# A change to a kernel

A Trainium2 kernel in raw Bass. Each change is traced through the code before it is run; then its result is given, and at the end why.

## The inputs

From the reference program:

~~~python
D_MODEL = 1024
BATCH = 1
SEQ = 512
DEPTH = 1
DEC_BATCH = 1
DEC_SEQ = 32
PAST_LEN = 128
CHUNK = 64
QBLOCK = 128
EPS = 1e-6
NEG_INF = -1e30
A_HEADS = 8
A_HEAD_DIM = 64
A_WIDTH = A_HEADS * A_HEAD_DIM
DECAY_LORA = 64
AAA_LORA = 64
GATE_LORA = 160
A_COLS = 3 * A_WIDTH + DECAY_LORA + AAA_LORA + GATE_LORA
GN_EPS = 64e-5
SPLIT_A = (A_WIDTH, 2 * A_WIDTH, 3 * A_WIDTH, 3 * A_WIDTH + DECAY_LORA,
           3 * A_WIDTH + DECAY_LORA + AAA_LORA)
B_HEADS = 4
B_HEAD_DIM = 64
B_VDIM = 2 * B_HEAD_DIM
B_QK_WIDTH = B_HEADS * 2 * B_HEAD_DIM
B_V_WIDTH = B_HEADS * B_VDIM
B_COLS = 2 * B_QK_WIDTH + B_V_WIDTH
GATE_COLS = 2 * D_MODEL
N_IN = A_COLS + B_COLS + GATE_COLS
SPLIT_IN = (A_COLS, A_COLS + B_QK_WIDTH, A_COLS + 2 * B_QK_WIDTH, A_COLS + B_COLS)
D_FF = ((8 * D_MODEL + 3 * 256 - 1) // (3 * 256)) * 256
kernel_name = 'rwkv7_diffattn_gated_streaming_encoder'
~~~

The reference program's inputs, by name, type and shape:

~~~text
x_prompt: float32 [1, 512, 1024]
x_sample: float32 [1, 32, 1024]
cache_k: float32 [1, 1, 128, 4, 2, 64]
cache_v: float32 [1, 1, 128, 4, 128]
state_wkv: float32 [1, 1, 8, 64, 64]
state_shift: float32 [1, 1, 1, 1824]
norm_mix_pre: float32 [1, 1024]
norm_mix_post: float32 [1, 1024]
norm_ffn_pre: float32 [1, 1024]
norm_ffn_post: float32 [1, 1024]
w_in: float32 [1, 1024, 5408]
b_gate: float32 [1, 2048]
rwkv_mu: float32 [1, 1824]
rwkv_w0: float32 [1, 512]
rwkv_w2: float32 [1, 64, 512]
rwkv_a0: float32 [1, 512]
rwkv_a2: float32 [1, 64, 512]
rwkv_g2: float32 [1, 160, 512]
rwkv_k_k: float32 [1, 512]
rwkv_k_a: float32 [1, 512]
rwkv_r_k: float32 [1, 8, 64]
rwkv_ln_w: float32 [1, 512]
rwkv_ln_b: float32 [1, 512]
diff_lq1: float32 [1, 64]
diff_lk1: float32 [1, 64]
diff_lq2: float32 [1, 64]
diff_lk2: float32 [1, 64]
diff_subln: float32 [1, 128]
w_out_a: float32 [1, 512, 1024]
w_out_b: float32 [1, 512, 1024]
w_o: float32 [1, 1024, 1024]
w_ffn_in: float32 [1, 1024, 5632]
w_ffn_out: float32 [1, 2816, 1024]
~~~

## The kernel

This version passes the check below. Parts that the changes do not touch are left out, as marked.

~~~python
import math
from contextlib import ExitStack
import numpy as np
import concourse.bass as bass
from concourse import mybir
ALU = mybir.AluOpType
ACT = mybir.ActivationFunctionType
AX = mybir.AxisListType
F32 = mybir.dt.float32
F32R = mybir.dt.float32r
P = 128
D = 1024
KT = D // P
SEQ, DEC, PAST = 512, 32, 128
TOK = SEQ + DEC
HALF = TOK // 2
J = TOK + 1
JS = SEQ + 1
CHUNK = 64
NCH = SEQ // CHUNK
EPS = 1e-6
NEG = -1e30
AH, AD = 8, 64
AW = AH * AD
CT = AW // P
GATE_LORA = 160
A_COLS = 3 * AW + 64 + 64 + GATE_LORA
GN_EPS = 64e-5
BH, BD_, BV = 4, 64, 128
BW = BH * BV
N_IN = A_COLS + 3 * BW + 2 * D
D_FF = ((8 * D + 3 * 256 - 1) // (3 * 256)) * 256
FT = D_FF // P
LAM_INIT = 0.8 - 0.6 * math.exp(0.0)
SCALE = BD_ ** -0.5
DECAY = math.exp(-0.5)
LEVELS = [2, 4, 8, 16]
B32 = 32
TILES = [(t * P, P) for t in range(SEQ // P)] + [(SEQ, DEC)]
NT = len(TILES)
SAMPLE = NT - 1
NC = 15
CCOL = [min(P * i, A_COLS - P) for i in range(NC)]
# ... lines 44 to 46 left out
PV_N = PV_BG + 2 * KT
K_ID, K_SC = 0, P
K_LS = K_SC + 2 * P
K_NM = K_LS + 2 * B32
K_I32 = K_NM + B32
K_BB = K_I32 + B32
K_ML = K_BB + 4
K_BD = K_ML + len(LEVELS) * 64
K_I64 = K_BD + P
K_SCAN = K_I64 + 64
K_N = K_SCAN + J
# ... lines 58 to 83 left out
C_ORDER = [CWA] + [CK + c for c in range(CT)] + [CG, CG2] + [b + c for c in range(CT) for b in (CR, CV)]
DENSE = [("c", i) for i in C_ORDER] + [("qkv", i) for i in range(12)]
# ... lines 86 to 89 left out
BLOCK = {d: n for n, d in enumerate(DENSE)}
DOWN_PARTS = [(0, 8), (8, 7), (15, 7)]
UNITS, SEGS = [], []
# ... lines 93 to 104 left out
UNIT_END = {u: max(n for n, s in enumerate(SEGS) if s[0] == u) + 1 for u in range(len(UNITS))}
BLOCK_END = {d: max(n for n, s in enumerate(SEGS) if s[1:] == d) + 1 for d in DENSE}
UNIT_OF = {}
# ... lines 108 to 112 left out
BY_TOKENS = -2
def nblocks(t):
    return TILES[t][1] // B32
def both(*step):
    return [("w", *step, g) for g in range(2)] if step[0] not in ("wm", "wd", "wt") else [(*step, g) for g in range(2)]
def invert_head(t):
    return both("sb0", t) + both("xi", t)
def invert_rows(t):
    rows = [both("wt", -1, t)]
    for lv in range(len(LEVELS)):
        rows += [both("wm", lv, t), both("wd", lv, t)]
        if lv + 1 < len(LEVELS) or nblocks(t) > 1:
            rows += [both("wt", lv, t)]
    if nblocks(t) > 1:
        rows += [both("wm", len(LEVELS), t), both("wd", len(LEVELS), t)]
    return rows
def state_rows(t):
    rows = [[s] for s in both("chain0", t)] + [both("q", t), both("ya", t) + both("yb", t)]
    return rows + ([[s] for s in both("chain1", t)] if t < SAMPLE else [])
def post_rows(t):
    return [[(st, t, g) for g in range(2)] for st in ("ymean", "yvar", "yrs")] + [[("yfin", t, g)] for g in range(2)]
def weave(main, *others):
    turns = [r for n in range(max(map(len, others), default=0)) for o in others for r in o[n:n + 1]]
    out = []
    for n, r in enumerate(main):
        out += r
        for x in turns[n * len(turns) // len(main):(n + 1) * len(turns) // len(main)]:
            out += x
    return out
def schedule():
    def dense(kind, i, part=0, parts=1):
        return ("dense", kind, i, part, parts)
    def skew(n, *stages):
        return [(st, i - k) for i in range(n + len(stages) - 1) for k, st in enumerate(stages) if 0 <= i - k < n]
    def first_pair(steps, blocks):
        halves = [("dense", *d, hf, BY_TOKENS) for hf in range(2) for d in blocks]
        return steps[:-2] + halves[:1] + steps[-2:-1] + halves[1:2] + steps[-1:] + halves[2:]
    def spread(n, places):
        return [(i + 1) * n // places - i * n // places for i in range(places)]
    s = first_pair(skew(NT, "normA", "normB"), [("c", i) for i in C_ORDER[:2]]) + [("params",)]
    beside = {
        2: [("shift", CWA), ("loraW",)],
        3: [("shift", CK)],
        4: [("shift", CK + 1), ("ksquare", 0)],
        5: [("shift", CK + 2), ("ksquare", 1), ("knorm", 0)],
        6: [("shift", CK + 3), ("ksquare", 2), ("knorm", 1)],
        7: [("shift", CG), ("ksquare", 3), ("knorm", 2)],
        8: [("shift", CG2), ("knorm", 3)],
        9: [("shift", CR), ("krsqrt",), ("loraG",)],
        10: [("shift", CV)],
        11: [("shift", CR + 1)],
        12: [("shift", CV + 1)],
        13: [("shift", CR + 2)],
        14: [("shift", CV + 2), ("rwA", 0)],
        15: [("shift", CR + 3), ("rwB", 0), ("rwA", 1)],
        16: [("shift", CV + 3)],
        17: [("rw2", 0), ("rwB", 1)],
        18: [("rwA", 2)],
        19: [("rw2", 1), ("rwB", 2)],
        20: [("rwA", 3)],
        21: [("rw2", 2), ("rwB", 3)],
        23: [("rw2", 3), ("shiftout",)],
    }
    for n in range(2, NC + 9):
        s += [dense(*DENSE[n])] + beside.get(n, [])
    s += [("ktok", 0), ("ktok", 1), dense("qkv", 9), ("ktok", 2), ("ktok", 3), dense("qkv", 10), ("ktok", 4), ("cache",)]
    s += [dense("qkv", 11)] + [("vtok", t) for t in range(NT)]
    pieces = [dense("gB", i, p, 4) for i in range(8) for p in range(4)]
    heads = [(t, h) for t in range(NT) for h in range(BH)]
    turns = spread(len(pieces), 3 * len(heads))
    def piece():
        n = turns.pop(0)
        out, pieces[:n] = pieces[:n], []
        return out
    s += [("attS", *heads[0]), ("attC", *heads[0]), ("attS", *heads[1])]
    sample = []
    for i, th in enumerate(heads):
        rows = [piece() + [("attP", *th)], piece()]
        if i + 1 < len(heads):
            rows[-1] += [("attC", *heads[i + 1])]
        if i + 2 < len(heads):
            rows[-1] += [("attS", *heads[i + 2])]
        rows += [piece() + [("attO", *th)]]
        if th[0] < SAMPLE:
            s += sum(rows, [])
        else:
            sample += rows
    fill = [dense("gA", i, p, 4) for i in range(8) for p in range(4)] + [dense("outB", i, p, 2) for i in range(8) for p in range(2)]
    def filler(n):
        out, fill[:n] = fill[:n], []
        return out
    first = invert_rows(0)
    scaled = [[("oA", t)] for t in range(SAMPLE)]
    s += [("oscale", 0)] + invert_head(0) + weave(sample, first[:-3], scaled)
    s += [("oscale", 1), ("oA", SAMPLE)]
    for t in range(NT):
        s += [("ofin", t)] + filler(1)
    s += weave([[("init0",)]] + first[-3:], [filler(1) for _ in range(3)])
    for t in range(NT):
        head = t < SAMPLE
        s += (both("sb0", t + 1) if head else []) + both("tok", t) + both("sk", t) + (both("xi", t + 1) if head else [])
        s += filler(1) + both("sb1", t) + both("gv", t) + both("wu", t) + filler(t == SAMPLE) + both("e", t) + filler(1)
        if t < SAMPLE:
            s += weave(invert_rows(t + 1), state_rows(t), post_rows(t - 1) if t else [], [filler(1) for _ in range(5)])
        else:
            s += weave(post_rows(t - 1), state_rows(t), [filler(1) for _ in range(4)])
        if t >= SAMPLE - 1:
            s += [("final", t, g) for g in range(2)]
        if t == SAMPLE - 1:
            s += [("init",)]
    for r in post_rows(SAMPLE):
        s += filler(1) + r
    s += filler(len(fill))
    s += [("ysplit", c) for c in range(CT)]
    s += [dense("outA", i) for i in range(8)]
    for r, kind in enumerate(("wo", "down")):
        for i in range(8):
            s += [dense(kind, i)] + ([("ztok", r, i - 1)] if i else [])
        s += [("ztok", r, 7), ("zS", r)]
        s += first_pair(skew(NT, "zA0", "zB", "zC"), [("ug", 0), ("uv", 0)]) + [("ffn",)] if r == 0 else [("zA1", t) for t in range(NT)]
    return s
SCHEDULE = schedule()
def fills(step):
    k = step[0]
    if k == "params":
        return ["pv"]
    if k in ("normB", "zC"):
        return ["n0", "n1"]
    if k == "cache":
        return ["ck"]
    if k in ("ktok", "vtok"):
        return [k[0]]
    if k == "attS":
        return ["s0", "s1"]
    if k == "attP":
        return ["pt"]
    if k in ("ofin", "attO"):
        return ["o"]
    if k == "shiftout":
        return ["s"]
    if k == "knorm":
        return ["q0", "q1"]
    if k == "rwA":
# ... lines 256 to 275 left out
SHIFT_AT = {c: n + 1 for n, c in enumerate(x[1] for x in SCHEDULE if x[0] == "shift")}
FILL = {}
for _s in SCHEDULE:
    for _f in fills(_s):
        FILL[(_s, _f)] = len(FILL)
XE = {}
for _s in SCHEDULE:
    if _s[:2] == ("w", "xi"):
        XE[(0, *_s[2:])] = len(XE) + 1
    elif _s[0] == "wd" and _s[1] < len(LEVELS) and (_s[1] + 1 < len(LEVELS) or nblocks(_s[2]) > 1):
        XE[(_s[1] + 1, *_s[2:])] = len(XE) + 1
def encoder_kernel(nc, i_, o_):
    ctx = ExitStack()
    phase2 = ExitStack()
    region = ExitStack()
    inner = ExitStack()
    def sb(name, shape, dt=F32, at=ctx):
        return at.enter_context(nc.sbuf_tensor(name, shape, dt))
    def sem(name):
        return ctx.enter_context(nc.semaphore(name))
    w_raw = sb("w_raw", [P, 2, D])
    w_hi = sb("w_hi", [P, 2, D], F32R)
    w_lo = sb("w_lo", [P, 2, D], F32R)
    gain = sb("gain", [P, D])
    pv = sb("pv", [P, PV_N])
    pvh = sb("pvh", [P, PV_N])
    ident = sb("ident", [P, P])
    ssq = sb("ssq", [P, NT])
    rms = sb("rms", [P, NT])
    rstd = sb("rstd", [P, NT])
    zsq = sb("zsq", [P, NT, KT])
    cst = sb("cst", [P, K_N], at=phase2)
    pv_rows = sb("pv_rows", [PV_N, P], at=phase2)
    oka = sb("oka", [P, CT], at=phase2)
    wa2 = sb("wa2", [P, AW], at=phase2)
    g2a = sb("g2a", [P, AW], at=phase2)
    g2b = sb("g2b", [P, AW], at=phase2)
    last = sb("last", [P, 2, NC], at=phase2)
    lastT = sb("lastT", [2 * NC, P], at=phase2)
    pend = sb("pend", [P, CT, NCH + 1], at=phase2)
    C = sb("C", [P, NC, J + 1], at=phase2)
    dtmp = sb("dtmp", [P, J], at=phase2)
    h_hi = sb("h_hi", [P, KT, TOK], F32R, at=region)
    h_lo = sb("h_lo", [P, KT, TOK], F32R, at=region)
    region.close()
    mb = sb("mb", [P, 8, TOK], at=phase2)
    ga = sb("ga", [P, 8, TOK], at=phase2)
    AR = sb("AR", [P, CT, 2, J], at=phase2)
    bonus = sb("bonus", [P, CT, J], at=phase2)
    mce = gain[:, 0:D // 2].rearrange("p (g b n) -> p g b n", g=2, b=4)
    xe = gain[:, D // 2:D].rearrange("p (g b n) -> p g b n", g=2, b=4)
    lt = wa2[:, :].rearrange("p (g h n) -> p g h n", g=2, h=4)
    sout = dtmp[:, 0:2 * 64].rearrange("p (k v) -> p k v", k=2)
    sio = C[:, CWA, 0:4 * P].rearrange("p (c k) -> p c k", c=CT)
    xs = sb("xs", [P, NT, D], at=region)
    xn = sb("xn", [P, 2, D], at=region)
    region.close()
    qkv = sb("qkv", [P, 12, TOK], at=region)
    vtok = sb("vtok", [P, NT, BW], at=region)
    ckT = sb("ckT", [P, BH, P], at=region)
    cv = sb("cv", [P, BW], at=region)
    kout = sb("kout", [P, 2, BW], at=region)
    ck_in = sb("ck_in", [P, BW], at=region)
    lamv = sb("lamv", [P, 5, BD_], at=region)
    sb("wkv_pad", [P, 448], at=region)
    probs = qkv[:, 8:12, :].rearrange("p a t -> p (a t)")[:, 0:4 * BW].rearrange("p (b n t) -> p b n t", b=2, n=2)
    region.close()
    o_hi = sb("o_hi", [P, BH, TOK], F32R, at=phase2)
    o_lo = sb("o_lo", [P, BH, TOK], F32R, at=phase2)
    gt = sb("gt", [P, 2, 4, 2 * P], at=phase2)
    rb = sb("rb", [P, 2, 4, P], at=phase2)
    xp = sb("xp", [P, 2, 4 * B32], at=phase2)
    xb = sb("xb", [P, 2, 4 * B32], at=phase2)
    xt = sb("xt", [P, 2, 4, B32], at=phase2)
    xe32 = sb("xe32", [P, 2, 2, 4 * B32], at=phase2)
    xte = sb("xte", [P, 2, 2, 4 * B32], at=phase2)
    tc = sb("tc", [P, 2, 2, B32], at=phase2)
    xt64 = sb("xt64", [P, 2, 4, P], at=phase2)
    ag = sb("ag", [P, 2, 4, 2, 64], at=phase2)
    wu = sb("wu", [P, 2, 4, 2, 64], at=phase2)
    lam2 = sb("lam2", [P, 4], at=phase2)
    nlam = sb("nlam", [P, 1], at=phase2)
    amax = sb("amax", [P, 4], at=phase2)
    asum = sb("asum", [P, 4], at=phase2)
    arec = sb("arec", [P, 4], at=phase2)
    ossq = sb("ossq", [P, NT * BH], at=phase2)
    orms = sb("orms", [P, NT * BH], at=phase2)
    orst = sb("orst", [P, NT * BH], at=phase2)
    subln = sb("subln", [P, BV], at=phase2)
    tmp = sb("tmp", [P, 9, J], at=region)
    region.close()
    gst = sb("gst", [P, 2, TOK], at=region)
    otok = sb("otok", [P, NT, BW], at=inner)
    pT = sb("pT", [P, 2, BW], at=inner)
    inner.close()
    tok = sb("tok", [P, 2, 3, 4, 64], at=inner)
    ebd = sb("ebd", [P, 2, 2, 2, P], at=inner)
    qT = sb("qT", [P, 2, 2, P], at=inner)
    mbd = sb("mbd", [P, 2, 2, 2, P], at=inner)
    inner.close()
    region.close()
    y_hi = sb("y_hi", [P, CT, TOK], F32R, at=region)
    y_lo = sb("y_lo", [P, CT, TOK], F32R, at=region)
    region.close()
    phase2.close()
    S = sb("S", [P, FT, 2, TOK], F32R)
    x1 = sb("x1", [P, NT, D])
    z = sb("z", [P, NT, D])
    zT = sb("zT", [P, TOK])
    gain2 = sb("gain2", [P, D])
    h2_hi = sb("h2_hi", [P, KT, TOK], F32R)
    h2_lo = sb("h2_lo", [P, KT, TOK], F32R)
    ftmp = z[:, :, :].rearrange("p t n -> p (t n)")
    f_t, f_s = ftmp[:, 0:TOK], ftmp[:, TOK:2 * TOK]
    gates = nc.dram_tensor("gates", [2 * KT, P, TOK], F32, kind="Internal").ap()
    dps = [ctx.enter_context(nc.psum_tensor(f"dense{i}", [P, 2, 512], F32)) for i in range(2)]
    side = [ctx.enter_context(nc.psum_tensor(f"side{i}", [P, 512], F32)) for i in range(4)]
    raw_loaded = [sem(f"raw_loaded{i}") for i in range(2)]
    hi_split, w_split = sem("hi_split"), sem("w_split")
    slot_ready = sem("slot_ready")
    seg_done = sem("seg_done")
    dense_read = [sem(f"dense_read{i}") for i in range(2)]
    filled = sem("filled")
    drained = [sem(f"drained{i}") for i in range(4)]
    vch, ach, gch = sem("vector_chain"), sem("scalar_chain"), sem("pool_chain")
    stored = sem("stored")
    kout_stored = [sem(f"kout_stored{i}") for i in range(2)]
    gate_stored = [sem(f"gate_stored{i}") for i in range(2)]
    names = """ident_loaded x_sq x_normed x_hi cst_loaded small_loaded att_loaded gain_loaded lam_prod lam_exp
# ... lines 405 to 410 left out
    def bank(step, f):
        return side[FILL[(step, f)] % 4]
    def open_bank(pe, step, f):
        n = FILL[(step, f)]
        if n >= 4:
            pe.wait_ge(drained[n % 4], n // 4)
        return side[n % 4]
    def full_bank(eng, step, f):
        n = FILL[(step, f)]
        eng.wait_ge(filled, n + 1)
        return side[n % 4]
    def drain_sem(step, f):
        return drained[FILL[(step, f)] % 4]
    def landed(eng, step, f):
        n = FILL[(step, f)]
        eng.wait_ge(drained[n % 4], n // 4 + 1)
    def block_full(eng, d):
        eng.wait_ge(seg_done, BLOCK_END[d])
        return dps[BLOCK[d] % 2]
    def block_sem(d):
        return dense_read[BLOCK[d] % 2]
    def block_landed(eng, d):
        eng.wait_ge(dense_read[BLOCK[d] % 2], BLOCK[d] // 2 + 1)
    class Chain:
        def __init__(self, eng, s):
            self.eng, self.s, self.count = eng, s, {}
        def __call__(self, ins):
            self.mark(ins, self.s, "")
        def mark(self, ins, s, name):
            self.count[name] = self.count.get(name, 0) + 1
            ins.then_inc(s, 1)
            self.eng.wait_ge(s, self.count[name])
    def x_rows(t):
        return i_["x_prompt"][0, t * P:(t + 1) * P, :] if t < SAMPLE else i_["x_sample"][0, :, :]
    def y_rows(t):
        return o_["y_prompt"][0, t * P:(t + 1) * P, :] if t < SAMPLE else o_["y_sample"][0, :, :]
# ... lines 447 to 451 left out
    w_fo = i_["w_ffn_out"][0].rearrange("(k p) n -> p k n", p=P)
    COL0 = {"qkv": A_COLS, "gB": A_COLS + 3 * BW + D, "gA": A_COLS + 3 * BW}
    block = ctx.enter_context(nc.Block())
    def state_landed(eng, t, ch, g):
        if ch:
            landed(eng, ("w", "chain0", t, g), "c")
        elif t == SAMPLE:
            landed(eng, ("init",), "s")
        elif t:
            landed(eng, ("w", "chain1", t - 1, g), "c")
        else:
            eng.wait_ge(s_["zeroed"], 1)
    def key_tiles(t):
        return [(kt * P, P) for kt in range(t + 1)] if t < SAMPLE else [(0, PAST), (PAST, DEC)]
    def chunks(t):
        return [(c, CHUNK) for c in range(2)] if t < SAMPLE else [(0, DEC)]
    def first(t):
        return TILES[t][0] if t < SAMPLE else JS
    N_SMALL, N_ATT = 16, 7
    @block.sync
    def _(sp):
        def rows(ap2, r0, n):
            sp.dma_start(pv_rows[r0:r0 + n, :], ap2).then_inc(s_["small_loaded"], 16)
        def load_parameters():
            sp.dma_start(cst[:, :], i_["cst"][:, :]).then_inc(s_["cst_loaded"], 16)
            for ap1, r0 in ((i_["state_shift"][0, 0, 0], PV_SHIFT), (i_["rwkv_mu"][0], PV_MU)):
                rows(ap1[0:14 * P].rearrange("(r c) -> r c", c=P), r0, 14)
                rows(ap1[A_COLS - P:A_COLS].rearrange("(r c) -> r c", c=P), r0 + 14, 1)
            for name, r0, n in (("rwkv_w0", PV_W0, 4), ("rwkv_a0", PV_A0, 4), ("rwkv_k_k", PV_KK, 4), ("rwkv_k_a", PV_KA, 4),
                                ("rwkv_ln_w", PV_LNW, 4), ("rwkv_ln_b", PV_LNB, 4), ("b_gate", PV_BG, 16)):
                rows(i_[name][0].rearrange("(r c) -> r c", c=P), r0, n)
            rows(i_["rwkv_r_k"][0].rearrange("(r a) c -> r (a c)", a=2), PV_RK, 4)
            sp.dma_start(wa2[0:64, :], i_["rwkv_w2"][0]).then_inc(s_["small_loaded"], 16)
            sp.dma_start(wa2[64:P, :], i_["rwkv_a2"][0]).then_inc(s_["small_loaded"], 16)
            sp.dma_start(g2a[:, :], i_["rwkv_g2"][0, 0:P, :]).then_inc(s_["small_loaded"], 16)
            sp.dma_start(g2b[G2P:P, :], i_["rwkv_g2"][0, P:GATE_LORA, :]).then_inc(s_["small_loaded"], 16)
            sp.dma_start(ck_in[:, :], i_["cache_k"][0, 0].rearrange("t h n d -> t (h n d)")).then_inc(s_["att_loaded"], 16)
            sp.dma_start(cv[:, :], i_["cache_v"][0, 0].rearrange("t h e -> t (h e)")).then_inc(s_["att_loaded"], 16)
            for n, name in enumerate(("diff_lq1", "diff_lk1", "diff_lq2", "diff_lk2")):
                sp.dma_start(lamv[:, n, :], i_[name][0].partition_broadcast(P)).then_inc(s_["att_loaded"], 16)
            sp.dma_start(subln[:, :], i_["diff_subln"][0].partition_broadcast(P)).then_inc(s_["att_loaded"], 16)
        for t in range(NT):
# ... lines 494 to 496 left out
        for u, (kind, n, part) in enumerate(UNITS):
# ... lines 498 to 511 left out
            dst = w_raw[:, slot, :]
            if kind in ("qkv", "gA", "gB", "c"):
                c0 = CCOL[n] if kind == "c" else COL0[kind] + n * P
                sp.dma_start(dst.rearrange("p (k n) -> p k n", k=KT), w_in[:, :, c0:c0 + P]).then_inc(raw_loaded[slot], 16)
# ... lines 516 to 527 left out
    def _(pool):
        def split(slot):
            nc.gpsimd.tensor_scalar(w_hi[:, slot, :], w_raw[:, slot, :], 1.0, 0.0, ALU.mult, ALU.add).then_inc(hi_split, 1)
        def split_lo(slot):
            nc.gpsimd.tensor_tensor(w_lo[:, slot, :], w_raw[:, slot, :], w_hi[:, slot, :].bitcast(F32),
                                    ALU.subtract).then_inc(w_split, 1)
        def unit(u):
            pool.wait_ge(raw_loaded[u % 2], 16 * (u // 2 + 1))
            if u >= 2:
                pool.wait_ge(seg_done, UNIT_END[u - 2])
            split(u % 2)
            pool.wait_ge(hi_split, u + 1)
            split_lo(u % 2)
        G = Chain(pool, gch)
        ready = [0]
        def units_up_to(u):
            for v in range(ready[0], min(u + 1, len(UNITS))):
                unit(v)
            ready[0] = max(ready[0], u + 1)
        nc.gpsimd.memset(g2b[0:G2P, :], 0.0).then_inc(s_["g2_zeroed"], 1)
        units_up_to(0)
        for step in SCHEDULE:
            k = step[0]
            if k == "dense" and step[3] == 0 and step[1:3] != ("uv", 0):
                units_up_to(UNIT_OF[step[1:3]][-1][0] + 1)
            elif k == "w" and step[1] == "xi":
                _, _, t, g = step
                n = TILES[t][1]
                if (t, g) == (0, 0):
                    pool.wait_ge(stored, 16 * (4 + NT))
                    for m in range(2):
                        pool.wait_ge(kout_stored[m], 16 * (3 - m))
                for p in range(2):
                    landed(pool, ("w", "sb0", t, g), f"b{p}")
# ... lines 562 to 564 left out
                nc.gpsimd.tensor_tensor(xb4, xb4, cst[0:n, K_I32:K_I32 + B32].unsqueeze(1).broadcast_to([n, 4, B32]),
                                        ALU.add).then_inc(s_["xb_init"], 1)
            elif k == "wd" and step[1] == len(LEVELS) - 1 and nblocks(step[2]) > 1:
                _, _, t, g = step
                pool.wait_ge(s_["xb_last"], 2 * t + g + 1)
# ... lines 570 to 599 left out
    def ffn_mm(pe, three, b, u):
        for n in range(KT):
            ins = three(dps[b % 2], w_hi[:, u % 2, n * P:(n + 1) * P], w_lo[:, u % 2, n * P:(n + 1) * P],
                        h2_hi[:, n, :], h2_lo[:, n, :], n == 0, n == KT - 1)
        ins.then_inc(seg_done, 1)
    def wkv_pe(pe, step, transposes, close):
        t, g = step[2], step[3]
        n, j0 = TILES[t][1], first(t)
        heads = [(c, p) for c in range(2) for p in range(2)]
        nb = nblocks(t)
        last_lv = len(LEVELS)
# ... lines 611 to 693 left out
        elif st == "e":
            landed(pe, ("w", "wu", t, g), "wu")
            landed(pe, ("w", "tok", t, g), "t0")
            for ch, ln in chunks(t):
                b = open_bank(pe, step, f"e{ch}")
                r0, r1 = 64 * ch, 64 * ch + ln
                for c, p in heads:
                    h = 2 * c + p
                    ins = pe.matmul(b[64 * p:64 * p + 64, c * 64:(c + 1) * 64], wu[r0:r1, g, h, 0, :], tok[r0:r1, g, 0, h, :],
                                    start=True, stop=True)
                close(ins, step, f"e{ch}")
        elif st in ("chain0", "chain1"):
            ch = int(st[-1])
            r0, r1 = 64 * ch, 64 * ch + chunks(t)[ch][1]
            b = open_bank(pe, step, "c")
            for c, p in heads:
                h = 2 * c + p
                out = b[64 * p:64 * p + 64, c * P + 64 * p:c * P + 64 * p + 64]
# ... lines 712 to 719 left out
        elif st == "q":
            b = open_bank(pe, step, "q")
            for p in range(2):
                landed(pe, ("w", "sb1", t, g), f"r{p}")
            for c, p in heads:
                h = 2 * c + p
                ins = pe.matmul(b[64 * p:64 * p + 64, c * n:(c + 1) * n], wu[0:n, g, h, 0, :], rb[0:n, g, h, 0:n],
                                start=True, stop=True)
            close(ins, step, "q")
        elif st == "ya":
            b = open_bank(pe, ("w", "yb", t, g), "y")
            for c, p in heads:
                h = 2 * c + p
                out = b[64 * p:64 * p + 64, c * n:(c + 1) * n]
# ... lines 734 to 747 left out
    def _(pe):
        count = [0]
        def close(ins, step, f):
            assert FILL[(step, f)] == count[0], (step, f)
            count[0] += 1
            ins.then_inc(filled, 1)
        def three(acc, whi, wlo, rhi, rlo, first, final, halves=(0, 1)):
            for n, (w, r) in enumerate(((whi, rhi), (whi, rlo), (wlo, rhi))):
                for hf in halves:
                    ins = pe.matmul(acc[:, hf, 0:HALF], w, r[:, hf * HALF:(hf + 1) * HALF],
                                    start=first and n == 0, stop=final and n == 2)
            return ins
        def dense(kind, i, part, parts_):
            d = (kind, i)
            b = BLOCK[d]
            if parts_ == BY_TOKENS:
                landed(pe, ("normB" if kind == "c" else "zC", (2, SAMPLE)[part]), "n1")
                pe.wait_ge(s_["x_sq" if kind == "c" else "xrms"], NT)
            if kind == "outB":
                landed(pe, ("ofin", SAMPLE), "o")
            if b >= 2 and part == 0:
                pe.wait_ge(dense_read[b % 2], b // 2)
            acc = dps[b % 2]
            parts = UNIT_OF[d]
            for p, (u, seg) in enumerate(parts):
                pe.wait_ge(w_split, u + 1)
                if kind in ("outA", "outB"):
                    hi, lo = (y_hi, y_lo) if kind == "outA" else (o_hi, o_lo)
                    ops = [(k * 256 + (i % 2) * P, hi[:, k, :], lo[:, k, :]) for k in range(CT)]
                elif kind == "wo":
                    ops = [(k * P, S[:, k, 0, :], S[:, k, 1, :]) for k in range(KT)]
                elif kind == "down":
                    k0, kn = DOWN_PARTS[p]
                    ops = [(k * P, S[:, k0 + k, 0, :], S[:, k0 + k, 1, :]) for k in range(kn)]
                else:
                    hi, lo = (h2_hi, h2_lo) if kind in ("ug", "uv") else (h_hi, h_lo)
                    ops = [(k * P, hi[:, k, :], lo[:, k, :]) for k in range(KT)]
                here = range(len(ops) * part // parts_, len(ops) * (part + 1) // parts_) if parts_ > 0 else range(len(ops))
                for n in here:
                    if kind == "outA" and i == 0:
                        pe.wait_ge(s_["y_done"], 2 * (n + 1))
                    if kind == "wo" and i == 0:
                        pe.wait_ge(s_["mix_done"], n + 1)
                    if kind == "down" and i == 0:
                        pe.wait_ge(s_["f_lo"], DOWN_PARTS[p][0] + n + 1)
                    c, rh, rl = ops[n]
                    ins = three(acc, w_hi[:, u % 2, c:c + P], w_lo[:, u % 2, c:c + P], rh, rl,
                                p == 0 and n == 0, p == len(parts) - 1 and n == len(ops) - 1,
                                (0, 1) if parts_ > 0 else (part,))
                if part == abs(parts_) - 1:
                    ins.then_inc(seg_done, 1)
        def transposes(step, f, pieces):
            b = open_bank(pe, step, f)
            for c0, src in pieces:
                n, m = src.shape[0], src.shape[1]
                ins = pe.transpose(b[0:m, c0:c0 + n], src, ident[0:n, 0:n])
            close(ins, step, f)
        pe.wait_ge(s_["ident_loaded"], 16)
        for step in SCHEDULE:
            k = step[0]
            if k == "dense":
                dense(*step[1:])
            elif k == "params":
                pe.wait_ge(s_["cst_loaded"], 16)
                pe.wait_ge(s_["small_loaded"], 16 * N_SMALL)
                transposes(step, "pv", [(0, pv_rows[:, :])])
            elif k == "normB":
# ... lines 815 to 817 left out
                for i in range(2):
                    transposes(step, f"n{i}", [(kk * n, xn[0:n, t % 2, (4 * i + kk) * P:(4 * i + kk + 1) * P])
                                               for kk in range(4)])
            elif k == "cache":
                pe.wait_ge(s_["att_loaded"], 16 * N_ATT)
                transposes(step, "ck", [(h * P, ck_in[:, h * P:(h + 1) * P]) for h in range(BH)])
            elif k in ("ktok", "vtok"):
                t0, n = TILES[step[1]]
                b0 = 4 if k == "ktok" else 8
                block_landed(pe, ("qkv", b0 + 2))
                block_landed(pe, ("qkv", b0 + 3))
                transposes(step, k[0], [(h * P, qkv[:, b0 + h, t0:t0 + n]) for h in range(BH)])
            elif k == "attS":
                _, t, h = step
                t0, n = TILES[t]
                keys = t0 + n if t < SAMPLE else PAST + DEC
                if (t, h) == (0, 0):
                    block_landed(pe, ("qkv", 7))
                if t == SAMPLE and h == 0:
                    landed(pe, ("cache",), "ck")
                for m in range(2):
                    b = open_bank(pe, step, f"s{m}")
                    lo, hi = 64 * m, 64 * m + 64
                    q = qkv[lo:hi, h, t0:t0 + n]
                    if t < SAMPLE:
                        ins = pe.matmul(b[0:n, 0:keys], q, qkv[lo:hi, 4 + h, 0:keys], start=True, stop=True)
                    else:
                        pe.matmul(b[0:n, 0:PAST], q, ckT[lo:hi, h, :], start=True, stop=True)
                        ins = pe.matmul(b[0:n, PAST:keys], q, qkv[lo:hi, 4 + h, t0:t0 + n], start=True, stop=True)
                    close(ins, step, f"s{m}")
            elif k == "attP":
# ... lines 849 to 851 left out
                pe.wait_ge(s_["sattn"], t * BH + h + 1)
                transposes(step, "pt", [(i * n, probs[0:n, pb, 0, c0:c0 + kn]) for i, (c0, kn) in enumerate(key_tiles(t))])
            elif k == "attO":
                _, t, h = step
                n = TILES[t][1]
# ... lines 857 to 859 left out
                if h == 0:
                    landed(pe, ("vtok", t), "v")
                kts = key_tiles(t)
                for i, (c0, kn) in enumerate(kts):
                    if t < SAMPLE:
                        v = vtok[0:P, i, h * BV:(h + 1) * BV]
                    else:
                        v = cv[:, h * BV:(h + 1) * BV] if i == 0 else vtok[0:DEC, SAMPLE, h * BV:(h + 1) * BV]
                    ins = pe.matmul(b[0:n, 0:BV], pT[0:kn, pb, i * n:(i + 1) * n], v,
                                    start=i == 0, stop=i == len(kts) - 1)
# ... lines 870 to 947 left out
                        ffn_mm(pe, three, b, FFN_UNIT0 + kk)
    @block.scalar
    def _(act):
        A = Chain(act, ach)
        n_stored = [0]
        f_act = nc.scalar.activation
        def store(dst, src):
            act.dma_start(dst, src).then_inc(stored, 16)
            n_stored[0] += 1
        def drain(ins, step, f):
            ins.then_inc(drain_sem(step, f), 1)
        def halves(hi, step, f, t0, n, name, k0):
            b = full_bank(act, step, f)
            f_act(hi[:, k0:k0 + 4, t0:t0 + n], b[:, 0:4 * n].rearrange("p (k n) -> p k n", k=4), ACT.Copy).then_inc(
                s_[name], 1)
        act.dma_start(ident[:, :], i_["cst"][:, K_ID:K_ID + P]).then_inc(s_["ident_loaded"], 16)
        for step in SCHEDULE:
            k = step[0]
            if k == "params":
                b = full_bank(act, step, "pv")
                A(f_act(pvh[:, :], b[:, 0:PV_N], ACT.Copy, scale=0.5))
                drain(f_act(pv[:, :], b[:, 0:PV_N], ACT.Copy), step, "pv")
            elif k == "normA":
                t = step[1]
                t0, n = TILES[t]
                act.wait_ge(x_sems[t], 16)
                A(f_act(dps[0][0:n, :, :], xs[0:n, t, :].rearrange("p (a b) -> p a b", a=2), ACT.Square,
                        accum_out=ssq[0:n, t:t + 1]))
                A.mark(f_act(rms[0:n, t:t + 1], ssq[0:n, t:t + 1], ACT.Sqrt, scale=1.0 / D, bias=EPS), s_["x_sq"], "x_sq")
            elif k == "normB":
                for i in range(2):
                    halves(h_hi, step, f"n{i}", *TILES[step[1]], "x_hi", 4 * i)
            elif k == "cache":
                act.wait_ge(s_["lam_prod"], 2)
                A.mark(f_act(lam2[:, 2:4], lam2[:, 0:2], ACT.Exp), s_["lam_exp"], "lam_exp")
                b = full_bank(act, step, "ck")
                drain(f_act(ckT[:, :, :], b[:, 0:BW].rearrange("p (h t) -> p h t", h=BH), ACT.Copy), step, "ck")
            elif k == "ktok":
                t = step[1]
                t0, n = TILES[t]
                if t >= 2:
                    act.wait_ge(kout_stored[t % 2], 16 * (t // 2))
                b = full_bank(act, step, "k")
                drain(f_act(kout[0:n, t % 2, :], b[0:n, 0:BW], ACT.Copy), step, "k")
                landed(act, step, "k")
                kd, r0 = (o_["k_prompt"], t0) if t < SAMPLE else (o_["k_sample"], 0)
                act.dma_start(kd[0, 0, r0:r0 + n].rearrange("t h n d -> t (h n d)"), kout[0:n, t % 2, :]).then_inc(
                    kout_stored[t % 2], 16)
            elif k == "vtok":
                t = step[1]
                t0, n = TILES[t]
                landed(act, step, "v")
                vd, r0 = (o_["v_prompt"], t0) if t < SAMPLE else (o_["v_sample"], 0)
                store(vd[0, 0, r0:r0 + n].rearrange("t h e -> t (h e)"), vtok[0:n, t, :])
            elif k == "attS":
                _, t, h = step
                t0, n = TILES[t]
                idx = t * BH + h
                pb = idx % 2
                keys = t0 + n if t < SAMPLE else PAST + DEC
                for m in range(2):
                    b = full_bank(act, step, f"s{m}")
                    act.wait_ge(s_["smax"], 2 * idx + m + 1)
                    drain(f_act(probs[0:n, pb, m, 0:keys], b[0:n, 0:keys], ACT.Exp, bias=amax[0:n, 2 * pb + m:2 * pb + m + 1],
                                scale=SCALE, accum_out=asum[0:n, 2 * pb + m:2 * pb + m + 1]), step, f"s{m}")
            elif k == "attP":
                _, t, h = step
                n = TILES[t][1]
                pb = (t * BH + h) % 2
                if (t, h) == (0, 0):
                    act.wait_ge(s_["rw_done"], CT)
                b = full_bank(act, step, "pt")
                if t < SAMPLE:
                    drain(f_act(pT[:, pb, 0:(t + 1) * n], b[:, 0:(t + 1) * n], ACT.Copy), step, "pt")
                else:
                    f_act(pT[:, pb, 0:n], b[:, 0:n], ACT.Copy).then_inc(ach, 1)
                    A.count[""] = A.count.get("", 0) + 1
                    drain(f_act(pT[0:DEC, pb, n:2 * n], b[0:DEC, n:2 * n], ACT.Copy), step, "pt")
            elif k == "attO":
                _, t, h = step
                n, idx = TILES[t][1], t * BH + h
                b = full_bank(act, step, "o")
                A(f_act(otok[0:n, t, h * BV:(h + 1) * BV], b[0:n, 0:BV], ACT.Copy))
                drain(f_act(b[0:n, 0:BV], b[0:n, 0:BV], ACT.Square, accum_out=ossq[0:n, idx:idx + 1]), step, "o")
            elif k == "oscale":
                n, a, b_ = ((P, 0, SAMPLE * BH), (DEC, SAMPLE * BH, NT * BH))[step[1]]
                landed(act, ("attO", SAMPLE if step[1] else SAMPLE - 1, BH - 1), "o")
                A.mark(f_act(orms[0:n, a:b_], ossq[0:n, a:b_], ACT.Sqrt, scale=1.0 / BV, bias=EPS), s_["o_rms"], "o_rms")
            elif k == "ofin":
                halves(o_hi, step, "o", *TILES[step[1]], "o_hi_done", 0)
            elif k == "shiftout":
                b = full_bank(act, step, "s")
                drain(f_act(lastT[:, :], b[0:2 * NC, 0:P], ACT.Copy), step, "s")
                landed(act, step, "s")
                for g, name in enumerate(("shift_prompt", "shift_sample")):
                    dst = o_[name][0, 0, 0]
                    store(dst[0:14 * P].rearrange("(r c) -> r c", c=P), lastT[g * NC:g * NC + 14, :])
                    store(dst[14 * P:A_COLS].rearrange("(r c) -> r c", c=A_COLS - 14 * P), lastT[g * NC + 14:g * NC + 15, G2P:P])
            elif k == "loraW":
                act.wait_ge(s_["shifted"], SHIFT_AT[CWA])
                A.mark(f_act(C[0:64, CWA, 1:1 + J], C[0:64, CWA, 1:1 + J], ACT.Tanh), s_["lora_a"], "lora_a")
            elif k == "loraG":
                act.wait_ge(s_["shifted"], max(SHIFT_AT[CG], SHIFT_AT[CG2]))
                A(f_act(C[:, CG, 1:1 + J], C[:, CG, 1:1 + J], ACT.Tanh, scale=0.5))
                A.mark(f_act(C[G2P:P, CG2, 1:1 + J], C[G2P:P, CG2, 1:1 + J], ACT.Tanh, scale=0.5), s_["lora_g"], "lora_g")
            elif k == "ksquare":
                c = step[1]
                act.wait_ge(s_["shifted"], SHIFT_AT[CK + c])
                A.mark(f_act(AR[:, c, 0, :], C[:, CK + c, 1:1 + J], ACT.Square, scale=pv[:, PV_KK + c:PV_KK + c + 1]),
                       s_["ksq"], "ksq")
            elif k == "krsqrt":
                act.wait_ge(s_["kinv"], CT)
                for c in range(CT):
                    A.mark(f_act(AR[:, c, 0, :], AR[:, c, 0, :], ACT.Sqrt), s_["ksqrt"], "ksqrt")
            elif k == "rwA":
                c = step[1]
                if c >= 2:
                    act.wait_ge(s_["rw_done"], c - 1)
                t0, t1, t4 = (tmp[:, sl + 3 * (c % 2), :] for sl in range(3))
                for f, t, col in (("w", t0, PV_W0), ("a", t1, PV_A0)):
                    for i, (a, b_) in enumerate(((0, HALF), (HALF, J))):
# ... lines 1069 to 1096 left out
            elif k == "w":
# ... lines 1098 to 1112 left out
                elif st == "yb":
                    b = full_bank(act, step, "y")
                    drain(f_act(AR[:, 2 * g:2 * g + 2, 1, j0:j0 + n], b[:, 0:2 * n].rearrange("p (c i) -> p c i", c=2),
                                ACT.Copy), step, "y")
            elif k == "wt" and step[1] + 1 < len(LEVELS):
                t, g = step[2], step[3]
                n = TILES[t][1]
                b = full_bank(act, step, "t")
                drain(f_act(xt[:, g, 0:nblocks(t), :], b[:, 0:n].rearrange("p (b i) -> p b i", i=B32), ACT.Copy), step, "t")
            elif k == "wm" and step[1] == len(LEVELS):
                b = full_bank(act, step, "m")
                drain(f_act(tc[:, step[3], :, :], b[:, 0:2 * B32].rearrange("p (b j) -> p b j", b=2), ACT.Copy, scale=-1.0),
                      step, "m")
            elif k == "wd" and step[1] == len(LEVELS):
                _, _, t, g = step
                b = full_bank(act, step, "d")
# ... lines 1129 to 1192 left out
            elif k == "ffn":
                pa, pb_ = dps[FFN_BLOCK0 % 2], dps[(FFN_BLOCK0 + 1) % 2]
                def pair(j, before):
                    act.wait_ge(seg_done, j * 2 + (FFN_SEG0 + 1))
                    if before:
                        act.wait_ge(dense_read[FFN_BLOCK0 % 2], j + FFN_BLOCK0 // 2)
                    f_act(f_t.rearrange("p (a b) -> p a b", a=2), pa[:, :, 0:HALF], ACT.Tanh, scale=0.5).then_inc(
                        s_["f_tanh"], 1)
                    act.wait_ge(dense_read[(FFN_BLOCK0 + 1) % 2], j + ((FFN_BLOCK0 + 1) // 2 + 1))
                    dst = S[:, bass.ds(j, 1), 0, :] if before else S[:, 0:1, 0, :]
                    f_act(dst, f_s.unsqueeze(1), ACT.Copy, scale=0.5).then_inc(s_["f_hi"], 1)
                pair(0, False)
                with act.Fori(1, FT) as j:
                    pair(j, True)
            elif k == "dense":
                _, kind, i, part, parts = step
                d = (kind, i)
# ... lines 1210 to 1216 left out
                acc = block_full(act, d)
                if kind == "qkv":
                    f_act(qkv[:, i, :].rearrange("p (a b) -> p a b", a=2), acc[:, :, 0:HALF], ACT.Copy).then_inc(
                        block_sem(d), 1)
                elif kind == "c":
# ... lines 1222 to 1249 left out
        act.wait_ge(stored, 16 * n_stored[0])
        act.wait_ge(kout_stored[0], 16 * 3)
        act.wait_ge(kout_stored[1], 16 * 2)
    @block.vector
    def _(dve):
        V = Chain(dve, vch)
        vec = nc.vector
        def drain(ins, step, f):
            ins.then_inc(drain_sem(step, f), 1)
        def rw_slots(c):
            return [tmp[:, sl, :] for sl in (3 * (c % 2), 3 * (c % 2) + 1, 3 * (c % 2) + 2, 6, 7, 8)]
        def low(hi, lo, step, f, t0, n, name, count, k0):
            b = full_bank(dve, step, f)
            dve.wait_ge(s_[name], count)
            drain(vec.tensor_tensor(lo[:, k0:k0 + 4, t0:t0 + n], b[:, 0:4 * n].rearrange("p (k n) -> p k n", k=4),
                                    hi[:, k0:k0 + 4, t0:t0 + n].bitcast(F32), ALU.subtract), step, f)
        def expand(lv, t, g):
            n, nb, s = TILES[t][1], nblocks(t), LEVELS[lv]
            src = xp[0:n, g, :].rearrange("p (b u s) -> p b u s", u=2, s=s)[:, :, 0, :]
            V.mark(vec.tensor_tensor(xe[0:n, g, 0:nb, :].rearrange("p b (j s) -> p b j s", s=s),
                                     src.unsqueeze(1).broadcast_to([n, nb, 64 // s, s]),
                                     cst[0:n, K_BB:K_BB + nb].unsqueeze(2).unsqueeze(3).broadcast_to([n, nb, 64 // s, s]),
                                     ALU.mult), s_["xe_set"], "xe_set")
        for step in SCHEDULE:
# ... lines 1274 to 1291 left out
            elif k == "normB":
                t = step[1]
                for i in range(2):
                    low(h_hi, h_lo, step, f"n{i}", *TILES[t], "x_hi", 2 * t + i + 1, 4 * i)
            elif k == "cache":
                dve.wait_ge(s_["att_loaded"], 16 * N_ATT)
                V(vec.tensor_scalar(subln[:, :], subln[:, :], 1.0 - LAM_INIT, None, ALU.mult))
                for m in range(2):
                    V(vec.tensor_tensor(lamv[:, 4, :], lamv[:, 2 * m, :], lamv[:, 2 * m + 1, :], ALU.mult))
                    V.mark(vec.tensor_reduce(lam2[:, m:m + 1], lamv[:, 4, :], AX.X, ALU.add), s_["lam_prod"], "lam_prod")
                dve.wait_ge(s_["lam_exp"], 1)
                V(vec.tensor_tensor(nlam[:, :], lam2[:, 3:4], lam2[:, 2:3], ALU.subtract))
                V(vec.tensor_scalar(nlam[:, :], nlam[:, :], -LAM_INIT, None, ALU.add))
            elif k == "vtok":
                n = TILES[step[1]][1]
                b = full_bank(dve, step, "v")
                drain(vec.tensor_copy(vtok[0:n, step[1], :], b[0:n, 0:BW]), step, "v")
            elif k == "attS":
                _, t, h = step
                t0, n = TILES[t]
                idx = t * BH + h
                pb = idx % 2
                keys = t0 + n if t < SAMPLE else PAST + DEC
                if idx >= 2:
                    landed(dve, ("attP", *divmod(idx - 2, BH)), "pt")
                for m in range(2):
                    b = full_bank(dve, step, f"s{m}")
# ... lines 1319 to 1322 left out
                    V.mark(vec.tensor_scalar(amax[0:n, c:c + 1], amax[0:n, c:c + 1], -SCALE, None, ALU.mult),
                           s_["smax"], "smax")
            elif k == "attC":
                _, t, h = step
                t0, n = TILES[t]
                pb = (t * BH + h) % 2
                keys = t0 + n if t < SAMPLE else PAST + DEC
                landed(dve, ("attS", t, h), "s0")
                landed(dve, ("attS", t, h), "s1")
                a0, a1 = arec[0:n, 2 * pb:2 * pb + 1], arec[0:n, 2 * pb + 1:2 * pb + 2]
                V(vec.reciprocal(arec[0:n, 2 * pb:2 * pb + 2], asum[0:n, 2 * pb:2 * pb + 2]))
                V(vec.tensor_tensor(a1, a1, nlam[0:n, :], ALU.mult))
                p0, p1 = probs[0:n, pb, 0, 0:keys], probs[0:n, pb, 1, 0:keys]
                V(vec.tensor_scalar(p0, p0, a0, None, ALU.mult))
                V.mark(vec.scalar_tensor_tensor(out=p0, in0=p1, scalar=a1, in1=p0, op0=ALU.mult, op1=ALU.add),
# ... lines 1338 to 1412 left out
            elif k == "w":
# ... lines 1414 to 1455 left out
                elif st == "q":
                    b = full_bank(dve, step, "q")
                    drain(vec.tensor_tensor(qT[:, g, :, 0:n], b[:, 0:2 * n].rearrange("p (c i) -> p c i", c=2),
                                            AR[:, 2 * g:2 * g + 2, 1, j0:j0 + n], ALU.add), step, "q")
            elif k == "wm" and step[1] < len(LEVELS):
                _, lv, t, g = step
                nb = nblocks(t)
# ... lines 1463 to 1465 left out
                drain(vec.tensor_tensor(mce[:, g, 0:nb, :].rearrange("p b (h j) -> p b h j", h=4), src,
                                        mask.unsqueeze(1).broadcast_to([P, nb, 4, 16]), ALU.mult), step, "m")
            elif k == "wd" and step[1] < len(LEVELS):
                _, lv, t, g = step
                n = TILES[t][1]
# ... lines 1471 to 1482 left out
                else:
                    V.mark(vec.transpose(xt64[0:n, g, :, 0:n], xp[0:n, g, :].rearrange("p (h i) -> p h i", h=4)),
                           s_["x64_set"], "x64_set")
            elif k == "wt" and step[1] + 1 == len(LEVELS):
                g = step[3]
                b = full_bank(dve, step, "t")
# ... lines 1489 to 1560 left out
            elif k == "ffn":
# ... lines 1562 to 1581 left out
                with dve.Fori(1, FT) as j:
                    pair(j, True)
            elif k == "dense":
                _, kind, i, part, parts = step
                d = (kind, i)
# ... lines 1587 to 1609 left out
_INS = ["x_prompt", "x_sample", "cache_k", "cache_v", "state_wkv", "state_shift", "norm_mix_pre", "norm_mix_post",
# ... lines 1611 to 1613 left out
_OUTS = [("y_prompt", (1, SEQ, D)), ("y_sample", (1, DEC, D)), ("k_prompt", (1, 1, SEQ, BH, 2, BD_)),
         ("v_prompt", (1, 1, SEQ, BH, BV)), ("wkv_prompt", (1, 1, AH, AD, AD)), ("shift_prompt", (1, 1, 1, A_COLS)),
         ("k_sample", (1, 1, DEC, BH, 2, BD_)), ("v_sample", (1, 1, DEC, BH, BV)), ("wkv_sample", (1, 1, AH, AD, AD)),
         ("shift_sample", (1, 1, 1, A_COLS))]
def kernel(**inputs):
# ... lines 1619 to 1622 left out
    for name in _INS:
        a = np.ascontiguousarray(inputs[name])
        arrays[f"in_{name}"] = a
        ins[name] = nc.dram_tensor(f"in_{name}", a.shape, F32, kind="ExternalInput").ap()
    arrays["in_cst"] = constants()
    ins["cst"] = nc.dram_tensor("in_cst", (P, K_N), F32, kind="ExternalInput").ap()
    for name, shape in _OUTS:
        outs[name] = nc.dram_tensor(f"out_{name}", shape, F32, kind="ExternalOutput").ap()
# ... lines 1631 to 1634 left out
~~~

## The check

Each version is built for the chip and then run in the instruction-level simulator with its race detector on. The run must end, and the outputs must be finite and agree with the reference within bounds. A version can fail by a data race, a semaphore race, a deadlock, NaN or inf, wrong values, a read of memory that it has not written, or a refusal by the build. The simulator fills memory that was never written with NaN and refuses most reads of bytes that still belong to an earlier tile. The race detector takes semaphore waits and drains, with what follows from them, as order. Queue order serves between TensorE's matmuls and transposes, except in the row-tile case below; on another engine it does not order a compute instruction's write after an earlier compute instruction's read, whatever the distance. It also counts as data races, when nothing orders them, two engines on one PSUM bank and 32-partition quadrant, reads included; two matmuls from different row tiles of one tiling mode into one bank and quadrant; and two Pool instructions in which different Q7 cores both read or both write the same 16 partitions, the cores being counted from each operand's start partition. A wait on an engine's compute instruction covers its earlier compute instructions. Most reads of SBUF or PSUM bytes last written under another tensor's name are refused, padding included.

## Change 1, to the kernel above

~~~diff
--- before.py
+++ after.py
@@ -175,16 +175,16 @@
     }
     for n in range(2, NC + 9):
         s += [dense(*DENSE[n])] + beside.get(n, [])
-    s += [("ktok", 0), ("ktok", 1), dense("qkv", 9), ("ktok", 2), ("ktok", 3), dense("qkv", 10), ("ktok", 4), ("cache",)]
-    s += [dense("qkv", 11)] + [("vtok", t) for t in range(NT)]
+    s += [dense("qkv", 9), ("ktok", 0), ("ktok", 1), dense("qkv", 10), ("ktok", 2), ("ktok", 3), ("ktok", 4), ("attS", 0, 0)]
+    s += [dense("qkv", 11), ("attC", 0, 0), ("cache",)]
     pieces = [dense("gB", i, p, 4) for i in range(8) for p in range(4)]
     heads = [(t, h) for t in range(NT) for h in range(BH)]
-    turns = spread(len(pieces), 3 * len(heads))
+    turns = [1] + spread(len(pieces) - 1, 3 * len(heads))
     def piece():
         n = turns.pop(0)
         out, pieces[:n] = pieces[:n], []
         return out
-    s += [("attS", *heads[0]), ("attC", *heads[0]), ("attS", *heads[1])]
+    s += [("attS", *heads[1])] + piece() + [("vtok", 0)]
     sample = []
     for i, th in enumerate(heads):
         rows = [piece() + [("attP", *th)], piece()]
@@ -192,7 +192,7 @@
             rows[-1] += [("attC", *heads[i + 1])]
         if i + 2 < len(heads):
             rows[-1] += [("attS", *heads[i + 2])]
-        rows += [piece() + [("attO", *th)]]
+        rows += [piece() + [("attO", *th)] + ([("vtok", th[0] + 1)] if th[0] < SAMPLE and th[1] == 1 else [])]
         if th[0] < SAMPLE:
             s += sum(rows, [])
         else:
~~~

### Trace

1. The hunks in order.
 - Hunk 1a: the five `ktok` steps move behind `dense("qkv", 9)` and `dense("qkv", 10)`, `("attS", 0, 0)` comes before `dense("qkv", 11)`, and `("attC", 0, 0)` comes before `("cache",)`. The block of `vtok` steps goes. Touched: `kout`, `probs`, `amax`, `arec`, `nlam`, `lam2`, side banks.
 - Hunk 1b: `turns` gains a leading 1 and spreads `len(pieces) - 1`.
 - Hunk 1c: `attS` of head 1, one gB piece and `vtok 0` open the attention part.
 - Hunk 2: `vtok t+1` follows `attO(t, 1)` for t < SAMPLE. Touched: `vtok`, qkv blocks 8 to 11.

2. Do the gB pieces still come out whole? There are 32 pieces and 20 heads. `turns` has 1 + 60 entries summing to 1 + 31 = 32, and `piece()` is called 1 + 3*20 = 61 times. Neither list runs out early.

3. `ktok` asks `block_landed(pe, ("qkv", b0 + 2))` and `b0 + 3` with b0 = 4, so blocks 6 and 7, both evacuated before qkv 9. Scalar's wait on `kout_stored[t % 2]` at t = 2, 3, 4 asks 16, 16, 32; stores of tiles 0, 1, then 0 and 2 were issued earlier in that same queue. This closes.

4. Can side banks deadlock? `FILL` is rebuilt from SCHEDULE, and each engine walks the same SCHEDULE, so fill numbers follow the new order. For `attS(0,0)`, PE fills s0 and s1, vector marks `smax` 1 and 2, scalar waits `2 * idx + m + 1` = 1, 2. `attC(0,0)` on vector waits for those two drains, and scalar reaches them before its `cache` step waits on `lam_prod`. No cycle is visible there.

5. Which operands does `attC(0,0)` need? Vector runs `vec.reciprocal(arec...)` from `asum`, written by the Exp accumulators and covered by the `landed` waits. Next is `V(vec.tensor_tensor(a1, a1, nlam[0:n, :], ALU.mult))`, with n = 128. Who writes `nlam` first? The printed writers are in vector's `cache` branch: `nlam = lam2[:, 3:4] - lam2[:, 2:3]`, then the add of `-LAM_INIT`. Those need `lam_exp`, whose Exp is in scalar's own `cache` branch.

6. Vector now meets `("attC", 0, 0)` before `("cache",)`. Its chain makes it issue the multiply before any of the lambda products exist. Before the change, `cache` preceded the first `attC`. No wait closes this, as the writer is later on the same queue. The read is of all 128 partitions of `nlam`.

7. Could the bytes hold an earlier tensor's data? From the base of `qkv` that region is 26112 + 10240 + 2048 + 2048 + 4096 + 2048 + 1280 + 1792 = 49664 bytes. From the same base `o_hi` through `wu` is 17408 + 8192 + 4096 + 1024*3 + 2048*2 + 512 + 4096*3 = 49664 bytes. So `lam2` and `nlam` lie past that overlay, and `xs`/`xn` (28672 bytes) end lower. `nlam` is fresh, hence NaN fill. The result would go into `a1`, then into `p0` through `scalar_tensor_tensor`.

8. A second suspicion: `probs` is a view of `qkv[:, 8:12, :]`, which are the blocks that `vtok` transposes. `attS(0,0)` has pb = 0: floats 0:128 and 512:640. That is block 8 tokens 0:128 and 512:544, and block 9 tokens 0:96. Formerly all `vtok` steps came before any `attS`. Now V of head 0 is overwritten by probabilities before `vtok 0` reads it. No line saves a copy.

9. Is there a race as well? `attS(0,1)` has pb = 1, m = 0: floats 1024:1152. `vtok 0` reads block 10 tokens 0:128, floats 1088:1216. Fills run s0, s1 of (0,0), ck, s0, s1 of (0,1), v; so `open_bank` for v waits for s1 of (0,0), four back. Its `block_landed` waits cover qkv 10 and 11, evacuated on scalar ahead of that Exp. Nothing orders the PE read against the Exp of (0,1), so a data race is open too. Later `vtok` steps meet the same overlay.

10. Which is met first? `attC(0,0)` needs only the Exps of `attS(0,0)`; `vtok 0` needs qkv 11 evacuated and comes two schedule entries after `cache`. The `nlam` read is certain on every schedule and comes earlier. NaN spreading and the race are its nearest rivals as the reported form.

11. Forecast: the version should fail by vector reading `nlam` before `cache` writes it. The overlay of `probs` on unread V would break it afterwards even without that.

Verdict before the run: it reads memory that it has not written, or goes out of bounds (chance of passing: 2 in 100).

### Result

The version read memory that it had not written, or went out of bounds.

~~~text
RuntimeError: Attempt to read data for sbuf tensor nlam (id: 58) accessed memory that's uninitialized
~~~

## Trying a fix

Steps 5 and 6 found it: the refused tensor `nlam` is read by `attC(0,0)`, which hunk 1a puts before `cache`. Steps 8 and 9 hold a second fault: `probs` covers unread V. Repair needs `cache` first and separate bytes for `probs`, keeping the late `vtok` steps.

~~~diff
--- before.py
+++ after.py
@@ -177,5 +177,5 @@
         s += [dense(*DENSE[n])] + beside.get(n, [])
     s += [dense("qkv", 9), ("ktok", 0), ("ktok", 1), dense("qkv", 10), ("ktok", 2), ("ktok", 3), ("ktok", 4), ("attS", 0, 0)]
-    s += [dense("qkv", 11), ("attC", 0, 0), ("cache",)]
+    s += [dense("qkv", 11), ("cache",), ("attC", 0, 0)]
     pieces = [dense("gB", i, p, 4) for i in range(8) for p in range(4)]
     heads = [(t, h) for t in range(NT) for h in range(BH)]
@@ -335,9 +335,8 @@
     ckT = sb("ckT", [P, BH, P], at=region)
     cv = sb("cv", [P, BW], at=region)
-    kout = sb("kout", [P, 2, BW], at=region)
-    ck_in = sb("ck_in", [P, BW], at=region)
-    lamv = sb("lamv", [P, 5, BD_], at=region)
-    sb("wkv_pad", [P, 448], at=region)
-    probs = qkv[:, 8:12, :].rearrange("p a t -> p (a t)")[:, 0:4 * BW].rearrange("p (b n t) -> p b n t", b=2, n=2)
+    probs = sb("probs", [P, 2, 2, BW], at=region)
+    ck_in = probs[:, 1, 0, :]
+    lamv = probs[:, 1, 1, 0:5 * BD_].rearrange("p (n d) -> p n d", n=5)
+    sb("wkv_pad", [P, 256], at=region)
     region.close()
     o_hi = sb("o_hi", [P, BH, TOK], F32R, at=phase2)
@@ -367,4 +366,5 @@
     gst = sb("gst", [P, 2, TOK], at=region)
     otok = sb("otok", [P, NT, BW], at=inner)
+    kout = otok[:, SAMPLE - 1:NT, :]
     pT = sb("pT", [P, 2, BW], at=inner)
     inner.close()
@@ -988,4 +988,6 @@
                 if t >= 2:
                     act.wait_ge(kout_stored[t % 2], 16 * (t // 2))
+                if t == 0:
+                    act.wait_ge(s_["rw_done"], CT)
                 b = full_bank(act, step, "k")
                 drain(f_act(kout[0:n, t % 2, :], b[0:n, 0:BW], ACT.Copy), step, "k")
@@ -1028,4 +1030,7 @@
                 n, idx = TILES[t][1], t * BH + h
                 b = full_bank(act, step, "o")
+                if h == 0 and t >= SAMPLE - 1:
+                    m = t - (SAMPLE - 1)
+                    act.wait_ge(kout_stored[m], 16 * (3 - m))
                 A(f_act(otok[0:n, t, h * BV:(h + 1) * BV], b[0:n, 0:BV], ACT.Copy))
                 drain(f_act(b[0:n, 0:BV], b[0:n, 0:BV], ACT.Square, accum_out=ossq[0:n, idx:idx + 1]), step, "o")
~~~

`nlam` is written before `attC`, and V stays intact until each `vtok`. The region still totals 49664 bytes. `ck_in` and `lamv` use the half of `probs` first written by `attS(0,1)`, after `cache`; `kout` uses the last two `otok` tiles, behind `rw_done` and `kout_stored` waits. The risks are left-out lines: `probs` now overlays `ag` and `wu`, likely unused until the sample attention ends, and `rw_done` likely covers every use of `tmp`. Chance of passing: 80 in 100.

The patched version passed the check.

The run confirms the patch as a whole, not on a chip: the read is preceded by its writes and V has its own bytes. It cures the fault. `attC(0,0)` no longer runs ahead of `cache`; the late `vtok` steps and early `attS(0,0)` stay. The first copy into `kout` gains a wait on `rw_done`, and the copies into the last two `otok` tiles gain waits on the stores of `kout`. The try names `ag` and `wu`, but `probs` also covers the last 1024 bytes per partition of `xt64`. That these three and `tmp` are not in use meanwhile rests in part on left-out lines, and no hunk was tested alone.

## Why change 1 failed

The rule is the check's own: a vector instruction's read of memory that was not written is refused. No semaphore can help while the writer stands later on the same queue. In the passing kernel `("cache",)` preceded every `attC`, and `V` waits after each write; together these protected the read.

A chip would be harmed too. The code shows a real use of undefined bytes: `a1` scales the second probability term in `scalar_tensor_tensor`, so head 0 of tile 0 would depend on whatever those bytes held (inferred, not run).

The trace in hindsight. Steps 5 and 6 decided it.

Step 1 is false in "the five `ktok` steps move behind `dense("qkv", 9)` and `dense("qkv", 10)`": `ktok` 0 and 1 stand before qkv 10, and `ktok` 4 already stood behind both. Step 4 is false in "each engine walks the same SCHEDULE": the printed sync code walks `UNITS`. Its conclusion on fill numbers stands, since tensor, scalar and vector, which fill and drain the side banks, do walk SCHEDULE. Step 10 is false in "two schedule entries after `cache`": `attS(0,1)` and one gB piece come between, so `vtok 0` is the third.

The recount confirms 61 piece calls, 49664 bytes on both sides and the `probs` overlaps. The result settles that `nlam` held no earlier bytes. The message does not bear on the overlay and race of steps 8 and 9; the patched version takes `probs` out of `qkv` and has neither.

To carry over. When a schedule shared by several engines is reordered, list every operand that each moved step reads or writes, and confirm that each read still comes after its write: on one queue the writer must be issued first and, off TensorE's matmuls and transposes, be covered by a wait or an explicit drain, and across queues the reader must be ordered after it.
